# A change to a kernel

A Trainium2 kernel in raw Bass. Each change is traced through the code before it is run; then its result is given, and at the end why.

## The inputs

From the reference program:

~~~python
D_MODEL = 1024
BATCH = 1
SEQ = 256
DEPTH = 2
GRID_W = 64
CTX_LEN = 256
EPS = 1e-6
N_MOD = 6
HEAD_DIM = 64
N_Q_HEADS = 8
N_KV_HEADS = 2
Q_PER_KV = N_Q_HEADS // N_KV_HEADS
WINDOW = 128
ATTN_BLOCK = 128
BAND = 3 * ATTN_BLOCK
ROPE_BASE = 10000.0
FNET_GROUPS = 4
FNET_GROUP_DIM = 128
FNET_WIDTH = FNET_GROUPS * FNET_GROUP_DIM
HYENA_WIDTH = 512
HYENA_ORDER = 2
SHORT_CONV = 3
FILTER_EMB = 33
FILTER_BANDS = (FILTER_EMB - 1) // 2
FILTER_HIDDEN = 64
DECAY_TARGET = 1e-2
FAST_DECAY_PCT = 0.3
SLOW_DECAY_PCT = 1.5
ATTN_WIDTH = N_Q_HEADS * HEAD_DIM
KV_WIDTH = N_KV_HEADS * HEAD_DIM
N_BRANCHES = 3
Q_OFF = 0
K_OFF = Q_OFF + ATTN_WIDTH
V_OFF = K_OFF + KV_WIDTH
F_OFF = V_OFF + KV_WIDTH
H_OFF = F_OFF + FNET_WIDTH
G_OFF = H_OFF + (HYENA_ORDER + 1) * HYENA_WIDTH
IN_WIDTH = G_OFF + N_BRANCHES * D_MODEL
N_EXPERTS = 16
N_GROUPS = 4
EXPERTS_PER_GROUP = N_EXPERTS // N_GROUPS
TOP_K = 2
EXPERT_FF = 1024
EXPERT_BLOCK = 128
~~~

The reference program's inputs, by name, type and shape:

~~~text
x: float32 [1, 256, 1024]
c: float32 [1, 1024]
ctx: float32 [1, 256, 1024]
c_ctx: float32 [1024]
w_mod: float32 [2, 1024, 6144]
b_mod: float32 [2, 6144]
norm_mix: float32 [2, 1024]
norm_ffn: float32 [2, 1024]
w_in: float32 [2, 1024, 5888]
attn_sink: float32 [2, 8]
conv_w: float32 [2, 3, 1536]
conv_b: float32 [2, 1536]
filt_w1: float32 [2, 33, 64]
filt_b1: float32 [2, 64]
filt_freq: float32 [2, 64]
filt_w2: float32 [2, 64, 64]
filt_b2: float32 [2, 64]
filt_w3: float32 [2, 64, 2048]
hyena_bias: float32 [2, 2, 512]
w_branch_attn: float32 [2, 512, 1024]
w_branch_fnet: float32 [2, 512, 1024]
w_branch_hyena: float32 [2, 512, 1024]
w_out: float32 [2, 1024, 1024]
w_router: float32 [1024, 16]
b_router: float32 [16]
w_exp_gate: float32 [2, 16, 1024, 1024]
w_exp_up: float32 [2, 16, 1024, 1024]
w_exp_down: float32 [2, 16, 1024, 1024]
norm_final: float32 [1024]
~~~

## The kernel

This version passes the check below. Parts that the changes do not touch are left out, as marked.

~~~python
from contextlib import ExitStack
import numpy as np
import concourse.bass as bass
from concourse import mybir
F32 = mybir.dt.float32
F32R = mybir.dt.float32r
I32 = mybir.dt.int32
ALU = mybir.AluOpType
ACT = mybir.ActivationFunctionType
AX = mybir.AxisListType
P = 128
D = 1024
KB = D // P
SEQ = 256
DEPTH = 2
# ... lines 16 to 20 left out
HY = 512
CH = 512
# ... lines 23 to 47 left out
K_ID, K_TRI, K_ONE = 0, 128, 256
# ... lines 49 to 51 left out
K_MASK = K_ROPE + 2 * 4 * HD
K_EXP = K_MASK + 2 * 512
# ... lines 54 to 59 stand in the diff
    return [tb for tb in range(4) if tb not in tokens_of(l)]
def early_blocks(l):
# ... lines 62 to 65 left out
    T = tokens_of(l)
    out = [("row", 0), ("row", 1)] if l == 0 else [("row", 0)]
    for tb in T:
# ... lines 69 to 83 left out
def plan_jobs(l):
    T = tokens_of(l)
    S = list(range(len(T) // 2))
# ... lines 87 to 96 left out
        for tb in T:
            job("act", "in", l, c, tb)
        for tb in late_rows(l) if c == "x2" else ():
            for half in range(2):
                job("dve", "hT", l, 0, tb, half)
    for tb in T:
        job("act", "in", l, "q", tb)
    for tb in range(4):
        job("act", "in", l, "kv", tb)
    for tb in T:
        job("act", "in", l, "f", tb)
    for tb in range(4):
        job("act", "kT", l, tb)
    for tb in T:
# ... lines 111 to 136 left out
    for tb in T:
# ... lines 138 to 145 left out
    for tb in T:
        for half in range(2):
# ... lines 148 to 172 left out
GROUPS = [(l, part) for l in range(DEPTH) for part in range(3)]
# ... lines 174 to 189 left out
ADDED = {}
for _u in range(2 * KB, 6 * KB):
# ... lines 192 to 198 stand in the diff
    def by_block(a):
        return a.reshape(2, P, -1).transpose(1, 0, 2).reshape(P, -1)
# ... lines 201 to 207 left out
    half = np.pi * (np.outer(255 - 2 * p, 2 * freq + 1) % 2048) / 1024
# ... lines 209 to 213 left out
    for i, at in enumerate((t // 64, t % 64)):
# ... lines 215 to 227 left out
def hybrid_kernel(nc, A, out):
    jobs = [(("fc",), "dve")]
# ... lines 230 to 235 stand in the diff
        jobs += plan_jobs(l)
    order = [n for n, _ in jobs]
    taker = dict(jobs)
    DONE = {n: i + 1 for i, n in enumerate(order)}
    TAKEN, seen = {}, {"act": 0, "dve": 0}
    for n in order:
        seen[taker[n]] += 1
        TAKEN[n] = seen[taker[n]]
# ... lines 244 to 264 left out
        for key, _, _ in mix[n_mix:until]:
# ... lines 266 to 275 left out
    with ctx:
# ... lines 277 to 294 left out
        ones = const[:, K_ONE:K_ONE + P]
# ... lines 296 to 303 left out
        def lent(a, n):
            return ring[:, M + a:M + a + n]
        z = lent(0, 6144).rearrange("p (t c n) -> p t c n", t=4, c=3)
        hT_flat = hT[:, :, :].rearrange("p k n -> p (k n)")
        filt_pm = [[lent(at, 2048).rearrange("p (s t n) -> p s t n", s=2, t=2) for at in (at0, at1)]
                   for at0, at1 in ((0, 3072), (8192, 10240))]
        filt_abs = [[[a.rearrange("p (t n) -> p t n", t=2) for a in two] for two in layer]
                    for layer in (((lent(8704, 1024), lent(2048, 1024)), (lent(9728, 1024), lent(5120, 1024))),
                                  ((hT_flat[:, 2048:3072], hT_flat[:, 0:1024]),
                                   (hT_flat[:, 3072:4096], hT_flat[:, 1024:2048])))]
# ... lines 314 to 320 stand in the diff
        hid = [a.rearrange("p (i n) -> p i n", i=4) for a in (lent(11264, 1024), mixed[:, 2560:3584])]
        pq = lent(11264, 1024).rearrange("p (i n) -> p i n", i=2)
# ... lines 323 to 328 left out
        rnorm = [[filt_abs[0][0][0][:, 1, :], mixed[:, 2560:3072]], [filt_abs[1][0][0][:, 1, :], lent(0, 512)]]
# ... lines 330 to 333 left out
        A_bc, B_bc = scale_shift[:, :, 0, :], scale_shift[:, :, 1, :]
# ... lines 335 to 337 left out
        hrow = work[:, 6144:8192].rearrange("p (i n) -> p i n", i=2)
# ... lines 339 to 416 left out
        tok_no = sb("tok_no", [P, 4])
        most = sb("most", [P, 1], I32)
# ... lines 419 to 425 stand in the diff
        ys_dram = nc.dram_tensor("ys_dram", (P * NE, D), F32, kind="Internal").ap()
        ys_over = [nc.dram_tensor(f"ys_over{l}", (P * NE * OVER_BLOCKS[l], D), F32, kind="Internal").ap()
                   for l in range(DEPTH)]
        h2_of = [nc.dram_tensor(f"h2_dram{l}", (P * len(tokens_of(l)), D), F32, kind="Internal").ap() for l in range(DEPTH)]
        row_tok_of = [nc.dram_tensor(f"row_tok{l}", (P * ROWS_PER_PART, 1), I32, kind="Internal").ap()
# ... lines 431 to 437 left out
        unit_loaded = [sem(f"unit_loaded{i}") for i in range(KB)]
        ride_loaded = [sem(f"ride_loaded{i}") for i in range(3)]
        unit_used = sem("unit_used")
# ... lines 441 to 443 left out
        mod_made = sem("mod_made")
        mm_done = sem("mm_done")
        act_took = sem("act_took")
        dve_took = sem("dve_took")
# ... lines 448 to 452 left out
        ab_loaded = sem("ab_loaded")
        g_loaded = sem("g_loaded")
        squared = sem("squared")
# ... lines 456 to 464 left out
        spec_stored = [sem(f"spec_stored{i}") for i in range(2)]
        spec_loaded = sem("spec_loaded")
        x_loaded = sem("x_loaded")
# ... lines 468 to 478 left out
        ab_second = sem("ab_second")
# ... lines 480 to 489 left out
        conv_done = sem("conv_done")
        spec_ready = sem("spec_ready")
# ... lines 492 to 531 left out
                                                  "st", "got", "pace")} for l in range(DEPTH)]
        ctx.enter_context(nc.allow_non_contiguous_dma(reason="small vectors laid along the partitions"))
# ... lines 534 to 540 stand in the diff
            if g == 1:
                return lent(11264, CH), lent(11264 + CH, CH)
            at = 2048 if g else 4608
            return mixed[:, at:at + CH], mixed[:, at + CH:at + 2 * CH]
        def unit_at(u):
            if u < KB:
                return unit_first[u], unit_loaded[u], 16
            i = unit_buffer(u)
            return unit_ride[i], ride_loaded[i], 16 * (UNITS_IN[i].index(u) + 1)
        def unit_src(u):
            l, part = GROUPS[u // KB]
# ... lines 552 to 604 left out
        def _(sp):
# ... lines 606 to 609 left out
            def conv_weights(l, c):
                if c == 2:
                    sp.wait_ge(conv_done, 3 * T_BEFORE[l] + len(tokens_of(l)))
                w, loaded = conv_w[c % 2], convw_loaded[c % 2]
# ... lines 614 to 629 left out
            for dst, src in filter_weights(0):
                sp.dma_start(dst, src).then_inc(filt_loaded[0], 16)
            for to, w in tap_weights(0):
                sp.dma_start(to, w).then_inc(taps_loaded[0], 16)
            for u in range(KB):
                dst, loaded, _ = unit_at(u)
                sp.dma_start(dst, unit_src(u)).then_inc(loaded, 16)
                if u == 2:
                    sp.dma_start(const[:, 0:K_HY], const_rows[:, 0:K_HY]).then_inc(const_loaded, 16)
            owner[3] = (unit_used, 1)
            n = 0
            for l in range(DEPTH):
                until = layer_start[l + 1] if l + 1 < DEPTH else len(mix)
                while n < until:
# ... lines 644 to 650 left out
                    for half in range(2):
                        wait_place(2 * s + half)
                        part = slice(half * k2, (half + 1) * k2)
                        if key[0] == "b" and key[2] == 0:
                            for g in range(NKV):
                                heads = src[:, 2 * k2 * g + half * k2:2 * k2 * g + (half + 1) * k2, :]
                                sp.dma_start(dst[g * HD:(g + 1) * HD, part, :], heads).then_inc(slot_loaded[2 * s + half], 16)
                        else:
                            sp.dma_start(dst[:, part, :], src[:, part, :]).then_inc(slot_loaded[2 * s + half], 16)
# ... lines 660 to 663 left out
                    if key[0] == "in":
                        seqs = range(len(tokens_of(l)) // 2)
                        if key[2] == "x1":
                            sp.wait_ge(mm_done, DONE[("hT", l, 0, 0, 0)])
                            if l == 0:
# ... lines 669 to 676 stand in the diff
                        elif key[2] == "x2" and not late_rows(l):
                            for s in seqs[1:]:
                                conv_rows(l, 0, s)
                            conv_weights(l, 2)
                        elif key[2] in ("q", "kv") and not late_rows(l):
# ... lines 682 to 687 left out
                def load(e, p):
                    i = position(e, p) % N_RAW
                    if isinstance(e, int) and e == 0 and p < N_RAW:
                        wait_place(i)
                        if i // 2 == 2:
                            sp.wait_ge(mm_done, DONE[("o", l, 1, tokens_of(l)[-1])])
                    else:
                        sp.wait_ge(lo_done, ready_at(e, p) + (l * PER_LAYER - N_RAW))
# ... lines 696 to 709 left out
                sp.wait_ge(dve_took, TAKEN[("tot", l)])
                busiest = sp.value_load(most[0:1, 0:1], min_val=0, max_val=512)
                with sp.If(busiest > P):
                    sp.wait_ge(w_used, (l + 1) * PER_LAYER)
                    if l + 1 == DEPTH:
                        for k in range(2):
                            sp.wait_ge(got_loaded[k], 32 * (l + 1))
# ... lines 717 to 735 left out
        def _(pool):
# ... lines 737 to 744 left out
            def bias_rows(g):
                l, part = GROUPS[g]
# ... lines 747 to 755 left out
            def store_group(g):
                l, part = GROUPS[g]
                pool.wait_ge(mod_made, g + 1)
                for j in range(4):
                    c = 4 * part + j
                    pool.dma_start(mod_dram[l, :, c // 2, (c % 2) * CH:(c % 2 + 1) * CH],
                                   group_stage(g)[0][32 * j:32 * j + 2, :]).then_inc(mod_stored, 16)
            def load_unit(u):
                dst, loaded, _ = unit_at(u)
                earlier = UNITS_IN[unit_buffer(u)]
                before = earlier[earlier.index(u) - 1] if u > earlier[0] else 0
                if before >= (KB if u < 5 * KB else 5 * KB):
                    if before < 2 * KB:
                        pool.wait_ge(unit_used, before + 1)
                    else:
                        pool.wait_ge(unit_added, ADDED[before])
                pool.dma_start(dst, unit_src(u)).then_inc(loaded, 16)
# ... lines 773 to 778 left out
            for r in (0, HALF_ROWS):
                pool.dma_start(hp_dram[:, r, :], zeros).then_inc(zero_stored, 16)
# ... lines 781 to 816 stand in the diff
                    for u in range(KB, KB + 2):
                        load_unit(u)
# ... lines 819 to 834 left out
                pool.wait_ge(y_ready, 2 * (T_BEFORE[l] + len(T)))
# ... lines 836 to 851 left out
                pool.dma_start(x[:, 0:2, :], x_src.rearrange("(t p) n -> p t n", p=P)).then_inc(x_loaded, 16)
                if len(T) > 2:
                    pool.dma_start(x[:, 2:4, :], A["ctx"][0].rearrange("(t p) n -> p t n", p=P)).then_inc(x_loaded, 16)
# ... lines 855 to 876 left out
                first_rows = row_tok_of[l][0:P * NE, :].rearrange("(p m) o -> p (m o)", p=P)
# ... lines 878 to 990 left out
        def _(act):
            took = [0]
            def take(name):
                assert taker[name] == "act" and TAKEN[name] == took[0] + 1, name
                took[0] += 1
                act.wait_ge(mm_done, DONE[name])
                return bank[(DONE[name] - 1) % N_BANK]
# ... lines 998 to 1007 left out
            def squares(ph, tbs, ready):
                for k, tb in enumerate(tbs):
                    ready(k)
                    dump = [hrow[:, i, :] for i in range(2)]
                    if k >= len(dump):
                        act.wait_ge(squared, SQUARES[ph] + k + 1 - len(dump))
                    nc.scalar.activation(dump[k % len(dump)], x[:, tb, :], ACT.Square,
                                         accum_out=stat[:, 0, k:k + 1]).then_inc(squared, 1)
            def square_of(ph, k, tb, out):
                nc.scalar.activation(out, x[:, tb, :], ACT.Square, accum_out=stat[:, 0, k:k + 1]).then_inc(squared, 1)
            def root(ph, at, nt, n=0):
                act.wait_ge(var_ready, ROOTS[ph] + n + 1)
                nc.scalar.activation(stat[:, 2, at:at + nt], stat[:, 1, at:at + nt], ACT.Sqrt).then_inc(root_ready, 1)
            def split_high(key):
                c = SPLIT_NO[key]
                s, v = slot_at[key]
                for q in range(4):
                    act.wait_ge(slot_loaded[2 * s + q // 2], v)
                    if c == 0:
                        act.wait_ge(unit_used, KB)
                    elif key[0] == "o" and key[2] == 1:
                        T = tokens_of(key[1])
                        act.wait_ge(dve_took, TAKEN[("b", key[1], 2, q // 2, T[min(2 * (q % 2) + 1, len(T) - 1)])])
                    else:
                        if q < 3:
                            act.wait_ge(split_used, 3 * (c - 1) + q + 1)
                        else:
                            act.wait_ge(mm_done, DONE[SPLIT[c - 1][1]])
                    cols, n = quarter(key, q)
                    nc.scalar.activation(high_of(key, q)[:, 0:n], ring[:, cols], ACT.Copy).then_inc(split_hi, 1)
                    yield
# ... lines 1039 to 1043 left out
            def transposed(l, tb):
                for half in range(2):
                    b = take(("hT", l, 1, tb, half))
                    nc.scalar.activation(hT[:, 4 * half:4 * half + 4, tb * P:(tb + 1) * P],
                                         b[:, :].rearrange("p (k n) -> p k n", k=4), ACT.Copy)\
                        .then_inc(act_took, 1)
            def logits(l, tb):
                b = take(("r", l, tb))
                nc.scalar.activation(rt[:, 0, tb * NE:(tb + 1) * NE], b[:, 0:NE], ACT.Copy).then_inc(act_took, 1)
# ... lines 1053 to 1059 left out
            def filter_step(l, g):
# ... lines 1061 to 1064 left out
                if g in (2, 3):
                    o = g - 2
                    for sign in (1, 0):
                        for tt in range(2):
                            act.wait_ge(dve_took, TAKEN[("f3", l, o, sign, tt)])
                            nc.scalar.activation(filt_abs[l][o][sign][:, tt, :], filt_pm[l][o][:, sign, tt, :], ACT.Abs)\
                                .then_inc(diff_abs, 1)
                if g in (5, 7):
                    o = g // 7
                    b = take(("fr", l, o))
                    nc.scalar.activation(rnorm[l][o], b[:, :], ACT.Copy).then_inc(act_took, 1)
            for kind, *what in OPENING:
# ... lines 1077 to 1087 stand in the diff
                def rows_high(tb):
                    for half in range(2):
# ... lines 1090 to 1095 stand in the diff
                    act.wait_ge(combined, T_BEFORE[l - 1] + tb + 1)
# ... lines 1097 to 1104 stand in the diff
                    for k, tb in enumerate(T):
                        if k == begin:
                            for _ in range(3):
                                next(ahead)
# ... lines 1109 to 1115 left out
                        nc.scalar.activation(hstage[:, i % 2, :], b[:, :], ACT.Copy).then_inc(act_took, 1)
                        act.wait_ge(act_took, took[0])
# ... lines 1118 to 1135 left out
                for tb in T:
                    b = take(("in", l, "q", tb))
                    if tb < 2:
                        nc.scalar.activation(qrow[:, tb, :], b[:, :], ACT.Copy).then_inc(act_took, 1)
                    else:
                        nc.scalar.activation(qrow[:, tb, :].rearrange("p (j g d) -> p g j d", g=2, j=4),
                                             b[:, :].rearrange("p (g j d) -> p g j d", g=2, j=4), ACT.Copy,
                                             scale=HD ** -0.5).then_inc(act_took, 1)
# ... lines 1144 to 1199 left out
                S = len(T) // 2
# ... lines 1201 to 1260 left out
                loaded = base_loads[l]
                Wb = l * PER_LAYER
                def high(e, p):
# ... lines 1264 to 1380 left out
        def _(dve):
            steps = [0]
            took = [0]
            def link(ins):
                steps[0] += 1
                ins.then_inc(dve_step, 1)
                dve.wait_ge(dve_step, steps[0])
            def take(name):
                assert taker[name] == "dve" and TAKEN[name] == took[0] + 1, name
                took[0] += 1
                dve.wait_ge(mm_done, DONE[name])
                return bank[(DONE[name] - 1) % N_BANK]
            def TT(o, a, b, op):
                return nc.vector.tensor_tensor(o, a, b, op)
            def modulation(g):
                part = GROUPS[g][1]
# ... lines 1397 to 1409 left out
            def add_unit(l, br, kind, q):
# ... lines 1411 to 1414 left out
                src, loaded, v = unit_at(u)
# ... lines 1416 to 1428 left out
            def hidden_layer(l, n):
# ... lines 1430 to 1436 left out
                dve.wait_ge(dve_took, took[0])
# ... lines 1438 to 1459 left out
            def tap_norm(l, o):
                b = take(("fn", l, o))
                nc.vector.reciprocal(rcol[l][:, o, :], b[:, 0:4]).then_inc(dve_took, 1)
                dve.wait_ge(dve_took, took[0])
                TT(norm_at[l][o], ident.unsqueeze(1).broadcast_to([P, 4, P]),
                   rcol[l][:, o, :].unsqueeze(2).broadcast_to([P, 4, P]), ALU.mult).then_inc(norm_spread, 1)
            def modulated(row, k, tb):
                link(nc.vector.scalar_tensor_tensor(out=row, in0=x[:, tb, :], scalar=stat[:, 3, k:k + 1],
                                                    in1=A_bc[:, tb // 2, :], op0=ALU.mult, op1=ALU.mult))
# ... lines 1469 to 1495 stand in the diff
                elif g in (2, 3):
                    for _ in taps(l, g - 2):
                        pass
                elif g in (4, 6):
                    tap_norm(l, g // 6)
                else:
                    tap_spectra(l, g // 7)
            def inverse_rms(ph, at, nt, n=0):
                cols = slice(at, at + nt)
                s0, s1, s2, s3, s4 = (stat[:, i, cols] for i in range(5))
                dve.wait_ge(squared, SQUARES[ph] + at + nt)
                nc.vector.tensor_scalar(s1, s0, 1.0 / D, EPS, ALU.mult, ALU.add).then_inc(var_ready, 1)
                dve.wait_ge(root_ready, ROOTS[ph] + n + 1)
                link(nc.vector.reciprocal(s3, s2))
                link(TT(s4, s3, s3, ALU.mult))
                link(TT(s4, s4, s1, ALU.mult))
                link(nc.vector.tensor_scalar(s4, s4, -0.5, 1.5, ALU.mult, ALU.add))
                link(TT(s3, s3, s4, ALU.mult))
            def split_low(key):
                for q in range(4):
                    dve.wait_ge(split_hi, 4 * SPLIT_NO[key] + q + 1)
# ... lines 1517 to 1529 stand in the diff
            nc.vector.tensor_copy(fcol, b[:, 0:3 * DEPTH].rearrange("p (i l) -> p l i", l=DEPTH)).then_inc(dve_took, 1)
            dve.wait_ge(dve_took, took[0])
# ... lines 1532 to 1540 stand in the diff
                    modulation(*what)
            dve.wait_ge(small_loaded, N_SMALL)
            link(nc.vector.tensor_copy(tok_no[:, :], tok_id[:, :]))
            def low_parts(l, tb, half, name, lo, in_sem, v):
                b = take(name)
                dve.wait_ge(in_sem, v)
                TT(lo[:, tb, 4 * half:4 * half + 4, :], back_to_front(b, tb),
                   hT_hi[:, 4 * half:4 * half + 4, tb * P:(tb + 1) * P].bitcast(F32), ALU.subtract).then_inc(dve_took, 1)
            def low_rows(l, tb):
                if l and tb < 2:
                    dve.wait_ge(x_stored[tb], 16)
# ... lines 1552 to 1573 stand in the diff
                for tb in late_rows(l):
                    next(low)
                    dve.wait_ge(mm_done, DONE[("hT", l, 0, tb - 2, 1)])
                    modulated(hrow[:, tb % 2, :], tb, tb)
# ... lines 1578 to 1583 left out
            def combine_last(l, k, tb):
# ... lines 1585 to 1589 left out
                dve.wait_ge(combined, T_BEFORE[l] + k + 1)
            def combine(l, k, tb):
# ... lines 1592 to 1594 left out
                dve.wait_ge(scaled, T_BEFORE[l] + k + 1)
# ... lines 1596 to 1600 left out
                dve.wait_ge(combined, T_BEFORE[l] + k + 1)
            def rotate(row, tb, nh, j):
# ... lines 1603 to 1608 left out
                TT(t0, row.rearrange("p (h d) -> p h d", h=nh), cos, ALU.mult).then_inc(dve_step, 1)
# ... lines 1610 to 1620 left out
            for l in range(DEPTH):
# ... lines 1622 to 1691 left out
                else:
# ... lines 1693 to 1702 left out
                    for c, name in ((1, "q"), (2, "kv")):
                        conv = convolve(c)
                        low = split_low(("in", l, name))
                        for k in range(nt):
                            next(low)
                            if c == 2 and k == nt - 1:
                                next(ahead)
                            next(conv)
                    turn_queries(ahead)
# ... lines 1712 to 1717 stand in the diff
                link(nc.vector.tensor_scalar(minus_sink, sink[:, l, :], -1.0, None, ALU.mult))
                def heads_of(a, j):
# ... lines 1720 to 1728 left out
                for i in range(len(pairs) + 3):
                    if i < len(pairs):
# ... lines 1731 to 1740 left out
                        dve.wait_ge(dve_took, took[0])
# ... lines 1742 to 1750 left out
                dve.wait_ge(dve_took, took[0])
# ... lines 1752 to 1754 left out
                S = nt // 2
                def weigh_spectrum(o, s):
                    for half in range(2):
# ... lines 1758 to 1764 left out
                        dve.wait_ge(dve_took, took[0])
                        ui = take(("u", l, o, s, (FI0, FI1)[half]))
                        link(TT(hy_tmp[:, 0, :], ui[:, :], im, ALU.mult))
                        TT(hy_tmp[:, 1, :], ui[:, :], re, ALU.mult).then_inc(dve_took, 1)
# ... lines 1769 to 1775 stand in the diff
                    y0, y1 = z[:, 2 * s, 0, :], z[:, 2 * s + 1, 0, :]
                    gate0, gate1 = z[:, 2 * s, 1 + o, :], z[:, 2 * s + 1, 1 + o, :]
                    dve.wait_ge(act_took, TAKEN[("c", l, o, s, 1)])
                    b = take(("c", l, o, s, 0))
                    link(TT(h0, b[:, :], odd, ALU.add))
                    TT(h1, b[:, :], odd, ALU.subtract).then_inc(dve_took, 1)
                    dve.wait_ge(dve_took, took[0])
                    if o == 0:
# ... lines 1784 to 1786 left out
                        TT(y1, h0, h1, ALU.subtract).then_inc(y_ready, 1)
# ... lines 1788 to 1790 left out
                    dve.wait_ge(y_ready, 2 * T_BEFORE[l] + 2 * (o * S + s + 1))
# ... lines 1792 to 1801 left out
                for br in range(3):
# ... lines 1803 to 1810 left out
                    TT(branch_lo[br][:, :, 0:w], branch_T[br][:, :, 0:w], branch_hi[:, :, 0:w].bitcast(F32),
                       ALU.subtract).then_inc(branch_low, 1)
# ... lines 1813 to 1820 left out
                    for n in range(2):
# ... lines 1822 to 1827 left out
                        for tb in T:
# ... lines 1829 to 1832 left out
                            dve.wait_ge(act_took, TAKEN[g])
                            gb = gate_half[n][:, tb, :]
                            m = merged[:, tb, n * CH:(n + 1) * CH]
                            if br == 0:
                                TT(m, b[:, :], gb, ALU.mult).then_inc(dve_took, 1)
                                dve.wait_ge(dve_took, took[0])
                                continue
                            TT(merge_tmp, b[:, :], gb, ALU.mult).then_inc(dve_took, 1)
                            dve.wait_ge(dve_took, took[0])
# ... lines 1842 to 1844 left out
                            else:
                                ins.then_inc(merged_ready, 1)
                                dve.wait_ge(merged_ready, 2 * T_BEFORE[l] + n * nt + T.index(tb) + 1)
# ... lines 1848 to 1858 left out
                dve.wait_ge(x_loaded, (64, 80)[l])
                for k, tb in enumerate(T):
                    for n in range(2):
                        b = take(("o", l, n, tb))
                        link(TT(out_tmp, b[:, :], G_bc[:, tb // 2, n * CH:(n + 1) * CH], ALU.mult))
                        xt = x[:, tb, n * CH:(n + 1) * CH]
                        TT(xt, xt, out_tmp, ALU.add).then_inc(dve_took, 1)
# ... lines 1866 to 1872 stand in the diff
                    return rt[:, i, 0:w16]
                def r4(i):
# ... lines 1875 to 1882 left out
                def low(e, p):
                    pos = position(e, p)
                    dve.wait_ge(hi_done, ready_at(e, p) + Wb)
                    TT(w_lo[:, pos % N_SPLIT, :], raw(pos % N_RAW), w_hi[:, pos % N_SPLIT, :].bitcast(F32),
                       ALU.subtract).then_inc(lo_done, 1)
# ... lines 1888 to 2005 left out
                def low_of(bk, hi, lo, half, par, made, out_sem, v):
                    dve.wait_ge(made, v)
                    part = slice(4 * half, 4 * half + 4)
# ... lines 2009 to 2055 left out
                dve.wait_ge(dve_took, TAKEN[("tot", l)])
# ... lines 2057 to 2071 left out
                if l + 1 < DEPTH:
# ... lines 2073 to 2076 left out
                    for _ in made:
                        pass
                    filter_step(l + 1, 3)
                    filter_step(l + 1, 4)
                    for k in range(2):
                        combine(l, k, T[k])
# ... lines 2083 to 2089 stand in the diff
                    for k, tb in enumerate(T):
                        add_last(l, k, tb)
# ... lines 2092 to 2099 left out
        def _(pe):
            at = [0]
            def begin(*name):
                i = at[0]
                assert order[i] == name, (order[i], name)
                if i >= N_BANK:
                    old = order[i - N_BANK]
                    pe.wait_ge(act_took if taker[old] == "act" else dve_took, TAKEN[old])
                at[0] += 1
                return bank[i % N_BANK]
            def mm(o, a, b, first, last):
                return nc.tensor.matmul(o, a, b, start=first, stop=last)
# ... lines 2112 to 2119 left out
            def modulation():
# ... lines 2121 to 2123 left out
                src, loaded, v = unit_at(u)
                if u == 0:
                    pe.wait_ge(c_ready, 1)
                if k == 0 and g:
                    pe.wait_ge(mod_made, g)
# ... lines 2129 to 2161 left out
            def tap_spectra(l, o):
                for k, (blk, sign) in enumerate(((FR0, 0), (FR1, 0), (FI0, 1), (FI1, 1))):
                    if k == spread_at(l):
                        pe.wait_ge(norm_spread, 2 * l + o + 1)
                        b = begin("fr", l, o)
                        mm(b[:, :], ones, norm_at[l][o].rearrange("p j n -> p (j n)"), True, True).then_inc(mm_done, 1)
                    b = begin("fk", l, o, k)
                    if l in FOLDED:
                        mm(b[:, :], dft[:, k % 2, (FR0, FI0)[k // 2], :], filt_pm[l][o][:, k // 2, k % 2, :], True, True)\
                            .then_inc(mm_done, 1)
                        continue
                    for tt in range(2):
                        ins = mm(b[:, :], dft[:, tt, blk, :], filt_pm[l][o][:, sign, tt, :], tt == 0, tt == 1)
                    ins.then_inc(mm_done, 1)
            def filter_step(l, g):
                if g == 0:
# ... lines 2178 to 2181 left out
                    mm(b[0:64, 0:SEQ], w1[l], feats[l], True, True).then_inc(mm_done, 1)
                elif g == 1:
# ... lines 2184 to 2187 left out
                    mm(b[:, 0:SEQ], w2[l], hid[l][0:64, 2, :], True, True).then_inc(mm_done, 1)
# ... lines 2189 to 2194 left out
                else:
                    tap_spectra(l, g // 7)
            pe.wait_ge(fcol_loaded, 16 * 7)
            b = begin("fc")
            mm(b[:, 0:3 * DEPTH], frows.rearrange("p h n -> p (h n)"), frow_id, True, True).then_inc(mm_done, 1)
            for kind, *what in OPENING:
                if kind == "unit":
# ... lines 2202 to 2207 stand in the diff
                nt = len(T)
                Lb = NE * l
# ... lines 2210 to 2213 left out
                def turn_row(p, k, tb, row):
                    for half in range(2):
# ... lines 2216 to 2219 left out
                        turn(b, row[:, half * 512:(half + 1) * 512], 4).then_inc(mm_done, 1)
# ... lines 2221 to 2313 left out
                for i in range(len(pairs) + 3):
# ... lines 2315 to 2330 left out
                    if i >= 3:
                        tb, j = pairs[i - 3]
                        kb = range(4) if tb < 2 else range(2, 4)
                        pe.wait_ge(act_took, TAKEN[("pt", l, tb, j, 1)])
# ... lines 2335 to 2342 left out
                pe.wait_ge(conv_done, 3 * (T_BEFORE[l] + nt))
                def spectrum(o, s):
                    for blk in (FR0, FI0, FR1, FI1):
                        b = begin("u", l, o, s, blk)
                        if o and blk == FR0:
                            if nt == 2:
                                keep_busy(b, 8)
                            pe.wait_ge(y_ready, 2 * T_BEFORE[l] + 2 * s + 1)
                        if o and blk == FI0:
                            pe.wait_ge(y_ready, 2 * T_BEFORE[l] + 2 * (s + 1))
                        mm(b[:, :], to_freq[:, blk, :], z[:, 2 * s + blk // 2, 0, :], True, True).then_inc(mm_done, 1)
                def halves(o, s):
# ... lines 2355 to 2361 stand in the diff
                        ins.then_inc(mm_done, 1)
                def first_gate(tb):
                    b = begin("g", l, 0, 0, tb)
# ... lines 2365 to 2374 left out
                def turn_y(tb, b):
                    pe.wait_ge(y_ready, 2 * T_BEFORE[l] + nt + T.index(tb) + 1)
# ... lines 2377 to 2620 left out
    for half, pos in ((0, t // 64), (1, t % 64)):
# ... lines 2622 to 2670 left out
~~~

## The check

Each version is built for the chip and then run in the instruction-level simulator with its race detector on. The run must end, and the outputs must be finite and agree with the reference within bounds. A version can fail by a data race, a semaphore race, a deadlock, NaN or inf, wrong values, a read of memory that it has not written, or a refusal by the build. The simulator fills memory that was never written with NaN and refuses most reads of bytes that still belong to an earlier tile. The race detector takes semaphore waits and drains, with what follows from them, as order. Queue order serves between TensorE's matmuls and transposes, except in the row-tile case below; on another engine it does not order a compute instruction's write after an earlier compute instruction's read, whatever the distance. It also counts as data races, when nothing orders them, two engines on one PSUM bank and 32-partition quadrant, reads included; two matmuls from different row tiles of one tiling mode into one bank and quadrant; and two Pool instructions in which different Q7 cores both read or both write the same 16 partitions, the cores being counted from each operand's start partition. A wait on an engine's compute instruction covers its earlier compute instructions. Most reads of SBUF or PSUM bytes last written under another tensor's name are refused, padding included.

## Change 1, to the kernel above

~~~diff
--- before.py
+++ after.py
@@ -54,6 +54,7 @@
 K_END = K_EXP + 64
 FR0, FR1, FI0, FI1 = range(4)
 FOLDED = (0,)
+FOLDS = 4
 def tokens_of(l):
     return [0, 1, 2, 3] if l < DEPTH - 1 else [0, 1]
 def late_rows(l):
@@ -192,7 +193,7 @@
     ADDED[_u] = ADDED.get(_u - 1, 0) + VECTORS[_u // KB]
 OPENING = [("filter", 0, 0), ("filter", 0, 1), ("unit", 0), ("filter", 0, 2), ("unit", 1), ("unit", 2), ("filter", 0, 3),
            ("unit", 3), ("unit", 4), ("filter", 0, 4), ("unit", 5), ("filter", 0, 6), ("unit", 6), ("unit", 7),
-           ("group", 0), ("filter", 0, 5), ("filter", 0, 7)]
+           ("group", 0), ("filter", 0, 5), ("spread",), ("filter", 0, 7)]
 def mirrored_constants():
     p, t, f = np.arange(P), np.arange(SEQ), np.arange(SEQ)
     held = np.concatenate([t[:P], t[:P - 1:-1]])
@@ -230,6 +231,8 @@
     for kind, *what in OPENING:
         if kind == "filter":
             jobs += [(n, filter_taker(n)) for n in filter_jobs(*what)]
+        elif kind == "spread":
+            jobs += [(("bc", j), "act") for j in range(4)]
     for l in range(DEPTH):
         for g in range(FILTER_STEPS if l else 0):
             jobs += [(n, filter_taker(n)) for n in filter_jobs(l, g)]
@@ -314,7 +317,7 @@
         merged = lent(0, 4096).rearrange("p (t n) -> p t n", t=4)
         spectra = lent(6144, 4096).rearrange("p (o b n) -> p o b n", o=2, b=4)
         made_spectra = [spectra, mixed[:, 0:4096].rearrange("p (o b n) -> p o b n", o=2, b=4)]
-        hstages = [lent(at, 1024).rearrange("p (i n) -> p i n", i=2) for at in (6144, 4096)]
+        hstages = [lent(at, 1024).rearrange("p (i n) -> p i n", i=2) for at in (10240, 4096)]
         gate_half = [lent(at, 2048).rearrange("p (t n) -> p t n", t=4) for at in (10240, 8192)]
         merge_tmp = lent(7168, 512)
         out_tmp = lent(7680, 512)
@@ -419,7 +422,7 @@
         pace = fcol[:, 0, 0:2]
         idx_beyond = c_raw[:, 0, :].rearrange("p (i t) -> p i t", i=2).bitcast(I32)
         const_rows, four_rows = (nc.inline_tensor(a, name=n).ap() for n, a in mirrored_constants().items())
-        spec_dram = nc.dram_tensor("spec_dram", (DEPTH, P, 2 * 4 * HY), F32, kind="Internal").ap()
+        spec_dram = nc.dram_tensor("spec_dram", (P, 2 * 4 * HY), F32, kind="Internal").ap()
         x_dram = nc.dram_tensor("x_dram", (P * 2, D), F32, kind="Internal").ap()
         mod_dram = nc.dram_tensor("mod_dram", (DEPTH, 2, 6, D), F32, kind="Internal").ap()
         hp_dram = nc.dram_tensor("hp_dram", (DEPTH * 2, 2 * HALF_ROWS, 3 * HY), F32, kind="Internal").ap()
@@ -534,7 +537,7 @@
         block = ctx.enter_context(nc.Block())
         T_BEFORE = [0, 4]
         SQUARES = [0, 4, 8, 12, 14]
-        ROOTS = [0, 1, 5, 7, 9]
+        ROOTS = [0, 2, 6, 8, 10]
         ROWS_AT = {(0, 0): 0, (0, 1): 4, (1, 0): 8, (1, 1): 12}
         N_SMALL = 16 * 4
         def group_stage(g):
@@ -669,8 +672,8 @@
                                 sp.wait_ge(mod_stored, 64)
                                 sp.wait_ge(zero_stored, 64)
                             conv_weights(l, 0)
-                            for o in range(2):
-                                sp.wait_ge(spec_stored[o], 16 * (l + 1))
+                            for o in () if l in FOLDED else range(2):
+                                sp.wait_ge(spec_stored[o], 16)
                             conv_weights(l, 1)
                             if not late_rows(l):
                                 conv_rows(l, 0, 0)
@@ -781,36 +784,40 @@
             for l in range(DEPTH):
                 pool.dma_start(row_tok_of[l].rearrange("(p m) o -> p (m o)", p=P), zero_i).then_inc(zero_stored, 16)
             pool.wait_ge(zero_stored, 16 * 4)
+            pool.wait_ge(unit_loaded[5], 16)
+            pool.dma_start(x[:, 0:2, :], A["x"][0].rearrange("(t p) n -> p t n", p=P)).then_inc(x_loaded, 16)
             pool.wait_ge(unit_loaded[6], 16)
-            pool.dma_start(x[:, 0:2, :], A["x"][0].rearrange("(t p) n -> p t n", p=P)).then_inc(x_loaded, 16)
+            pool.wait_ge(x_loaded, 16)
             pool.dma_start(x[:, 2:4, :], A["ctx"][0].rearrange("(t p) n -> p t n", p=P)).then_inc(x_loaded, 16)
             store_group(0)
             pool.wait_ge(mod_stored, 64)
-            for seq, loaded in ((0, ab_loaded), (1, ab_second)):
-                pool.dma_start(A_bc[:, seq, :], mod_dram[0, seq, 1, :].partition_broadcast(P)).then_inc(loaded, 16)
-                pool.dma_start(B_bc[:, seq, :], mod_dram[0, seq, 0, :].partition_broadcast(P)).then_inc(loaded, 16)
+            pool.dma_start(A_bc[:, 1, :], mod_dram[0, 1, 1, :].partition_broadcast(P)).then_inc(ab_second, 16)
+            pool.dma_start(B_bc[:, 1, :], mod_dram[0, 1, 0, :].partition_broadcast(P)).then_inc(ab_second, 16)
             def add_bias(l):
-                pool.wait_ge(spec_loaded, 16 * (l + 1))
+                if l in FOLDED:
+                    pool.wait_ge(spec_ready, FOLDS)
+                else:
+                    pool.wait_ge(spec_loaded, 16)
                 for o in range(2):
                     bias = A["hyena_bias"][l, o].partition_broadcast(P).unsqueeze(1).broadcast_to([P, 2, HY])
                     pool.dma_start(spectra[:, o, 0:2, :], bias, accum_op=ALU.add).then_inc(bias_added, 16)
             def store_spectra(l):
                 for o in range(2):
                     pool.wait_ge(dve_took, TAKEN[("fk", l, o, 3)])
-                    pool.dma_start(spec_dram[l, :, o * 4 * HY:(o + 1) * 4 * HY],
+                    pool.dma_start(spec_dram[:, o * 4 * HY:(o + 1) * 4 * HY],
                                    made_spectra[l][:, o, :, :].rearrange("p b n -> p (b n)")).then_inc(spec_stored[o], 16)
             pool.dma_start(const[:, K_HY:], const_rows[:, K_HY:]).then_inc(const_rest, 16)
-            store_spectra(0)
             for l in range(DEPTH):
                 T = tokens_of(l)
                 Lb = NE * l
                 pool.wait_ge(mm_done, DONE[("hT", l, 0, 3, 1)])
                 pool.dma_start(four_d[:, 0:2 * P], A["k_four"][:, 1024:1280]).then_inc(four_loaded, 16)
                 pool.dma_start(four, four_rows).then_inc(four_loaded, 16)
-                pool.wait_ge(conv_done, 3 * (T_BEFORE[l] + len(T)))
-                for o in range(2):
-                    pool.wait_ge(spec_stored[o], 16 * (l + 1))
-                pool.dma_start(spectra.rearrange("p o b n -> p (o b n)"), spec_dram[l]).then_inc(spec_loaded, 16)
+                if l not in FOLDED:
+                    pool.wait_ge(conv_done, 3 * (T_BEFORE[l] + len(T)))
+                    for o in range(2):
+                        pool.wait_ge(spec_stored[o], 16)
+                    pool.dma_start(spectra.rearrange("p o b n -> p (o b n)"), spec_dram).then_inc(spec_loaded, 16)
                 g1 = UNITS_BEFORE[l + 2] // KB
                 pool.wait_ge(mm_done, DONE[("qT", l, T[-1])])
                 if l == 0:
@@ -1077,11 +1084,22 @@
                 if kind == "filter":
                     filter_step(*what)
                     if what == [0, 5]:
-                        squares(0, range(4), lambda k: act.wait_ge(x_loaded, 32))
-                        root(0, 0, 4)
+                        squares(0, range(2), lambda k: act.wait_ge(x_loaded, 16))
                     if what == [0, 7]:
-                        for _ in split_high(("in", 0, "v")):
-                            pass
+                        high = split_high(("in", 0, "v"))
+                        for _ in range(2):
+                            next(high)
+                        act.wait_ge(unit_used, KB)
+                        act.wait_ge(x_loaded, 32)
+                        for tb in (2, 3):
+                            square_of(0, tb, tb, hT_flat[:, tb * D:(tb + 1) * D])
+                        act.wait_ge(squared, 4)
+                elif kind == "spread":
+                    for j in range(4):
+                        b = take(("bc", j))
+                        to = (B_bc, A_bc)[j // 2][:, 0, (j % 2) * CH:(j % 2 + 1) * CH]
+                        nc.scalar.activation(to, b[:, :], ACT.Copy).then_inc(act_took, 1)
+                    root(0, 0, 2)
             for l in range(DEPTH):
                 T = tokens_of(l)
                 Lb = NE * l
@@ -1090,6 +1108,10 @@
                         high_parts(l, tb, half, ("hT", l, 0, tb, half), hT_high)
                 for tb in T:
                     rows_high(tb)
+                    if (l, tb) == (0, 0):
+                        for _ in high:
+                            pass
+                        root(0, 2, 2, 1)
                 if late_rows(l):
                     weigh(l - 1, late_rows(l), GOT_LATE[l - 1])
                 def late_square(tb):
@@ -1097,8 +1119,6 @@
                     square_of(2 * l, tb, tb, got_a[:, tb, :])
                 hstage = hstages[l]
                 i = 3 * T_BEFORE[l]
-                if l == 0:
-                    act.wait_ge(spec_stored[0], 16)
                 for c, name in enumerate(("v", "x1", "x2")):
                     ahead = split_high(("in", l, ("x1", "x2", "q")[c]))
                     begin, end = (len(T) - 1, len(T)) if c == 0 else (0, len(T) // 2)
@@ -1469,27 +1489,20 @@
                 TT(row, row, B_bc[:, tb // 2, :], ALU.add).then_inc(rows_ready, 1)
             def tap_spectra(l, o, beside=()):
                 dve.wait_ge(act_took, TAKEN[("fr", l, o)])
-                odd = (lent(11264, HY), lent(HY, HY))[l]
-                for part in range(2) if l in FOLDED else ():
-                    low, high = (made_spectra[l][:, o, 2 * part + i, :] for i in range(2))
-                    b = take(("fk", l, o, 2 * part))
-                    TT(low, b[:, :], rnorm[l][o], ALU.mult).then_inc(dve_took, 1)
-                    dve.wait_ge(dve_took, took[0])
-                    for _ in beside:
-                        break
-                    b = take(("fk", l, o, 2 * part + 1))
-                    link(TT(odd, b[:, :], rnorm[l][o], ALU.mult))
-                    link(TT(high, odd if part else low, low if part else odd, ALU.subtract))
-                    TT(low, low, odd, ALU.add).then_inc(dve_took, 1)
-                    dve.wait_ge(dve_took, took[0])
-                    for _ in beside:
-                        break
-                for k in () if l in FOLDED else range(4):
+                for k in range(4):
                     b = take(("fk", l, o, k))
                     TT(made_spectra[l][:, o, k, :], b[:, :], rnorm[l][o], ALU.mult).then_inc(dve_took, 1)
                     dve.wait_ge(dve_took, took[0])
                     for _ in beside:
                         break
+            def fold_spectra(l):
+                for o in range(2):
+                    for part in range(2):
+                        low, high = (made_spectra[l][:, o, 2 * part + i, :] for i in range(2))
+                        a, b = (high, low) if part else (low, high)
+                        link(TT(high, a, b, ALU.subtract))
+                        nc.vector.scalar_tensor_tensor(out=low, in0=low, scalar=2.0, in1=high, op0=ALU.mult,
+                                                       op1=ALU.add if part else ALU.subtract).then_inc(spec_ready, 1)
             def filter_step(l, g):
                 if g < 2:
                     hidden_layer(l, g)
@@ -1517,13 +1530,6 @@
                     cols, n = quarter(key, q)
                     TT(m_lo[:, cols], ring[:, cols], high_of(key, q)[:, 0:n].bitcast(F32), ALU.subtract).then_inc(split_lo, 1)
                     yield
-            def first_rows(low):
-                next(low)
-                dve.wait_ge(ab_loaded, 32)
-                for tb in range(2):
-                    modulated(hrow[:, tb, :], tb, tb)
-                    yield
-                    yield
             link(nc.vector.memset(side[0:64, :], 1.0))
             link(nc.vector.memset(side[64:P, :], -1.0))
             b = take(("fc",))
@@ -1532,9 +1538,12 @@
             for kind, *what in OPENING:
                 if kind == "filter":
                     if what == [0, 7]:
-                        inverse_rms(0, 0, 4)
+                        inverse_rms(0, 0, 2)
+                        dve.wait_ge(act_took, TAKEN[("bc", 3)])
+                        modulated(hrow[:, 0, :], 0, 0)
                         low = split_low(("in", 0, "v"))
-                        tap_spectra(0, 1, first_rows(low))
+                        next(low)
+                        tap_spectra(0, 1)
                     else:
                         filter_step(*what)
                 elif kind == "group":
@@ -1552,22 +1561,25 @@
                 for half in range(2):
                     low_parts(l, tb, half, ("hT", l, 0, tb, half), hT_lo, hT_high, 8 * l + 2 * tb + half + 1)
             def first_norm(l, low=()):
-                ph = 2 * l
-                dve.wait_ge(ab_loaded, 32 * (ph + 1))
                 T = tokens_of(l)
                 for tb in T:
                     if tb >= 2:
                         dve.wait_ge(mm_done, DONE[("hT", l, 0, tb - 2, 1)])
-                    if l == 0 and tb == 2:
+                    if (l, tb) == (0, 1):
+                        modulated(hrow[:, 1, :], 1, 1)
+                        low_rows(0, 0)
+                        next(low)
+                        next(low)
+                        inverse_rms(0, 2, 2, 1)
                         dve.wait_ge(ab_second, 32)
-                    if l and tb:
-                        low_rows(l, tb - 1)
-                    if tb >= 2 or l and tb:
+                    elif l == 0 and tb:
                         modulated(hrow[:, tb % 2, :], tb, tb)
-                    if l == 0 and tb:
-                        low_rows(l, tb - 1)
                         for _ in low:
                             pass
+                        low_rows(l, tb - 1)
+                    elif tb:
+                        low_rows(l, tb - 1)
+                        modulated(hrow[:, tb % 2, :], tb, tb)
                 low_rows(l, T[-1])
             def late_norm(l, low):
                 inverse_rms(2 * l, 2, 2, 1)
@@ -1712,6 +1724,8 @@
                     turn_keys()
                 for _ in split_low(("g", l, 0, 0)):
                     pass
+                if l in FOLDED:
+                    fold_spectra(l)
                 pairs = head_pairs(l)
                 pb = NH // NKV * T_BEFORE[l]
                 dve.wait_ge(mm_done, DONE[("fy", l, nt // 2 - 1, 3)])
@@ -1769,7 +1783,7 @@
                         dve.wait_ge(dve_took, took[0])
                         link(TT(yr, yr, hy_tmp[:, 0, :], ALU.subtract))
                         TT(yi, yi, hy_tmp[:, 1, :], ALU.add).then_inc(spec_ready, 1)
-                        dve.wait_ge(spec_ready, 2 * (o * S + s) + half + 1 + 2 * T_BEFORE[l])
+                        dve.wait_ge(spec_ready, FOLDS + 2 * (o * S + s) + half + 1 + 2 * T_BEFORE[l])
                 def unfold(o, s):
                     odd = odd_half[:, (o * S + s) % 2, :]
                     h0, h1 = hy_tmp[:, 0, :], hy_tmp[:, 1, :]
@@ -1866,7 +1880,7 @@
                         dve.wait_ge(dve_took, took[0])
                     inverse_rms(2 * l + 1, k, 1, k)
                     if k == 0:
-                        dve.wait_ge(ab_loaded, 32 * (2 * l + 2))
+                        dve.wait_ge(ab_loaded, 32 * (2 * l + 1))
                     modulated(h2row[k], k, tb)
                 w16 = nt * NE
                 def r(i):
@@ -2083,7 +2097,7 @@
                     filter_step(l + 1, 5)
                     filter_step(l + 1, 6)
                     inverse_rms(2 * (l + 1), 0, 2)
-                    dve.wait_ge(ab_loaded, 32 * (2 * (l + 1) + 1))
+                    dve.wait_ge(ab_loaded, 32 * 2 * (l + 1))
                     modulated(hrow[:, 0, :], 0, 0)
                     filter_step(l + 1, 7)
                 else:
@@ -2202,6 +2216,12 @@
                     modulation()
                 elif kind == "filter":
                     filter_step(*what)
+                elif kind == "spread":
+                    pe.wait_ge(mod_made, 1)
+                    for j in range(4):
+                        b = begin("bc", j)
+                        row = slice(32 * j, 32 * j + 1)
+                        mm(b[:, :], ones[row, :], group_stage(0)[0][row, :], True, True).then_inc(mm_done, 1)
             pe.wait_ge(small_loaded, N_SMALL)
             for l in range(DEPTH):
                 T = tokens_of(l)
@@ -2355,7 +2375,7 @@
                     for odd in (1, 0):
                         b = begin("c", l, o, s, odd)
                         if odd:
-                            pe.wait_ge(spec_ready, 2 * T_BEFORE[l] + 2 * (o * (nt // 2) + s + 1))
+                            pe.wait_ge(spec_ready, FOLDS + 2 * T_BEFORE[l] + 2 * (o * (nt // 2) + s + 1))
                         for half in range(2):
                             k = 2 * odd + half
                             ins = mm(b[:, :], from_freq[:, k, :], Yspec[:, s, k, :], half == 0, half == 1)
~~~

### Trace

1. Hunks in order.
   - `FOLDS = 4` is a new constant. OPENING gains `("spread",)`, and four `("bc", j)` jobs taken by ACT enter the bank rotation.
   - `hstages[0]` moves from lent 6144 to 10240. `spec_dram` loses its layer axis. `ROOTS` becomes `[0, 2, 6, 8, 10]`.
   - SP skips the `spec_stored` wait before `conv_weights(0, 1)`.
   - Pool splits the x loads, loads only sequence 1 of `A_bc`/`B_bc`, and neither stores nor reloads layer 0's spectra. `add_bias(0)` waits on `spec_ready`.
   - ACT squares two rows, copies the spread, then splits two quarters, squares rows 2 and 3 into `hT_flat`, and later splits the rest. Its `spec_stored` wait goes.
   - DVE makes raw spectra, folds them later, and reorders the first norm. `ab_loaded` and `spec_ready` thresholds shift. PE gains four K=1 matmuls.

2. Is the spread legal and right? `row = slice(32 * j, 32 * j + 1)` gives partitions 0, 32, 64, 96. lhsT is [1,128], rhs [1,512], and the output is one 2 KiB bank. The four use different row tiles, but each calls `begin`, so consecutive jobs take different banks, and reuse waits on `act_took`. `store_group` puts stage row 32j, sequence 0, at `c // 2` with c = j. So j=0,1 is modulation 0 (B) and j=2,3 is modulation 1 (A), which `(B_bc, A_bc)[j // 2]` matches. PE waits `mod_made >= 1`, as Pool's store does. ACT may read PSUM and write SBUF. It closes.

3. Could the opening hang?
   - ACT: fr 0, squares 0 and 1 after `x_loaded` 16, bc 0..3, then `root(0, 0, 2)` waits `var_ready` 1.
   - DVE: filter 5, `squared` 2, `var_ready` 1, `root_ready` 1, `act_took` for bc 3, `modulated(hrow 0)`, `next(low)` needing `split_hi` 1, then fk.
   - PE issues bc before filter 7, whose fr needs `norm_spread` 2 from filter 6, earlier on DVE. ACT takes fr 1 and makes `split_hi` 1 and 2.

   No cycle forms.

4. The second pair of rows.
   - ACT squares tb 2 and 3 after `x_loaded` 32 and waits `squared` 4. After `rows_high(0)` it makes quarters 2 and 3, then `root(0, 2, 2, 1)` waits `var_ready` 2.
   - DVE at tb=1 modulates row 1, makes `low_rows(0, 0)`, takes q1 and q2 (`split_hi` 3), and raises `var_ready` to 2. `root_ready` reaches 2.
   - At tb=2 it waits for PE's turn of row 0, reuses `hrow` 0 and takes q3. At tb=3 the generator is empty.
   - ROOTS: phase 0 has two roots, phase 1 four (2..5), phase 2 two (6, 7), phase 3 from 8.

   The counts agree.

5. The squares' dumps: `hT_flat[:, 2048:4096]` is written after `unit_used >= KB`, so the first units' readers are done. Later ACT writes follow `act.wait_ge(squared, 4)`. `hrow` 0 and 1 were dumped by ACT, and DVE waits `squared` 2 before writing them. No fault here.

6. The fold. Part 0: high = L−O, low = 2L−(L−O) = L+O. Part 1: high = O−L, low = 2L+(O−L) = L+O. These equal the removed forms. `link` orders the read of high, and four STTs raise `spec_ready` to 4. Weigh counts for layer 0 run to 4+8 and layer 1 starts at FOLDS+8, matching both edited waits. Pool's bias waits for 4, hence for every fold. Where `add_bias` is called is left out.

7. `ab_loaded`: layer 0 no longer adds 32 for the first norm. The later uses want 32, 64 and 96, and the edits give `32*(2*0+1)`, `32*2`, `32*(2*1+1)`. The wait dropped from `first_norm` in layer 1 is preceded by the 64 wait before `modulated(hrow 0)`. `ab_second` guards sequence 1. Consistent.

8. Do layer 0's spectra survive at lent 6144..10240? `hstage` now occupies 10240..11264, clear of it. `gate_half[0]` starts there too, but PE's gate matmuls follow `conv_done` for all blocks, and hence the stores of `hstage`. `filt_abs[0][1][0]` covers 9728..10752, but its last reader is fr 1, which ACT took. Printed buffers do not clobber.

9. The removed SP wait: `for o in () if l in FOLDED else range(2)`. What did it order? In layer 0, `spec_stored[1]` implied `TAKEN[("fk", 0, 1, 3)]`, the end of `tap_spectra(0, 1)` on DVE. That code reads `rnorm[0][1]`, which is `mixed[:, 2560:3072]`, not the ring. What remains in this branch ahead of `conv_weights(0, 1)` is `mm_done` for `("hT", 0, 0, 0, 0)`, `mod_stored` 64 and `zero_stored`.

10. Does that `mm_done` imply the rnorm reads are over? DVE now runs `modulated(hrow[:, 0, :], 0, 0)` before `tap_spectra(0, 1)`. PE issues filter 7's five jobs, then hT. Its `begin` waits only for the job N_BANK back; with eight banks that is bc 1. So hT 0 can finish while DVE still multiplies fk 0..3 by `rnorm[0][1]`. Nothing printed orders SP's DMA after those reads.

11. Where is `conv_w[1]`? Its definition is left out. The position of the wait tells something: it stands after `conv_weights(l, 0)` and before `conv_weights(l, 1)`, and it is kept for layer 1, whose spectra lie in `mixed[:, 0:4096]`. In layer 1 no `conv_rows` follows it at this point, because `late_rows(1)` exists. So the second weight buffer appears to lie in `mixed` 0..4096. `mod_stored` ahead of `conv_weights(0, 0)` suggests that the first covers the group stage at 4608..5632. Buffers of 3·512 columns ending at 5632 and 4096 would put `conv_w[1]` at 2560..4096, over `rnorm[0][1]`. That is an inference, not a printed address.

12. If instead `conv_w[1]` lay in the ring's spectra, dropping the wait would let it overwrite live spectra, which is again unordered. Only a place outside both `mixed` 2560..3072 and the ring's spectra escapes.

13. Weighing: the counts, the fold and the handshakes hold, so deadlock and wrong arithmetic are unlikely. The weakest place is the SP load of `conv_w[1]` against DVE's reads of `rnorm[0][1]`, whose only order ran through the removed store. The forecast is a data race there, with real doubt because the address is unseen.

Verdict before the run: it fails with a data race (chance of passing: 42 in 100).

### Result

The version passed the check. It also gave the right result on a Trainium2 chip.

## Why change 1 passed

A near version failed with a semaphore race:

~~~text
SemaphoreRace: Activation (I-1498) waits for semaphore $152 x_loaded >= 16, which can be met by Pool (I-766) (incremented it to 16) and also by Pool (I-768) (incremented it to 32): on hardware the wait may pass after either.
~~~

From that version to this one:

~~~diff
--- before.py
+++ after.py
@@ -673,5 +673,5 @@
                                 sp.wait_ge(zero_stored, 64)
                             conv_weights(l, 0)
-                            for o in range(2):
+                            for o in () if l in FOLDED else range(2):
                                 sp.wait_ge(spec_stored[o], 16)
                             conv_weights(l, 1)
@@ -788,4 +788,5 @@
             pool.dma_start(x[:, 0:2, :], A["x"][0].rearrange("(t p) n -> p t n", p=P)).then_inc(x_loaded, 16)
             pool.wait_ge(unit_loaded[6], 16)
+            pool.wait_ge(x_loaded, 16)
             pool.dma_start(x[:, 2:4, :], A["ctx"][0].rearrange("(t p) n -> p t n", p=P)).then_inc(x_loaded, 16)
             store_group(0)
@@ -1093,5 +1094,5 @@
                         for tb in (2, 3):
                             square_of(0, tb, tb, hT_flat[:, tb * D:(tb + 1) * D])
-                        root(0, 2, 2, 1)
+                        act.wait_ge(squared, 4)
                 elif kind == "spread":
                     for j in range(4):
@@ -1111,4 +1112,5 @@
                         for _ in high:
                             pass
+                        root(0, 2, 2, 1)
                 if late_rows(l):
                     weigh(l - 1, late_rows(l), GOT_LATE[l - 1])
~~~

The easiest place to break is `x_loaded`, counted by two separate loads while ACT now starts on the first alone: `squares(0, range(2), lambda k: act.wait_ge(x_loaded, 16))`. Pool loads rows 0 and 1 (0 to 16), then rows 2 and 3 (16 to 32). `pool.wait_ge(x_loaded, 16)` keeps the second DMA from being issued until the first has given its full 16. ACT's wait for 16 therefore means the first load, and its later wait for 32 means both.

The near version lacked that line. Its message names the wait: Activation I-1498 on `x_loaded >= 16`, which Pool I-766 or Pool I-768 could meet. The wait on `unit_loaded[6]` between the loads says nothing about `x_loaded`.

The rule is in the message, and the Trainium skill's DMA page gives the chip's side: engines finish independently, so with two DMAs in flight on one semaphore, early increments of the second can fill the count while the first is still landing. ACT could then square rows not yet loaded.

The kernel before the change waited for 32, the total of both loads, so which finished first did not matter. This version passed in the simulator and gave the right result on the chip.

The trace in hindsight. Steps 11 to 13 went wrong. From the positions of waits they derived an address for `conv_w[1]`, over `rnorm[0][1]`, and forecast a race on it. Nothing printed gives that address, and the pass shows no such race; whether the buffers are disjoint or ordered otherwise is not shown. Step 10's eight banks were likewise assumed.

Step 9 asked only what the removed `spec_stored` wait had ordered. It did not draw the consequence of what step 1 had noted: `store_spectra(0)` is removed too, so no printed line increments `spec_stored` for layer 0. Kept, `sp.wait_ge(spec_stored[o], 16)` would likely have left SP waiting with layer 0 unfinished (not run to that end). `for o in () if l in FOLDED else range(2)` is thus a needed partner of the removed store.

Step 3 used "after `x_loaded` 16" without asking which DMA could supply the 16. Step 1 noted the split load but not `pool.wait_ge(x_loaded, 16)`, the line that answers it.

To carry over. When a change lowers a wait to part of a DMA semaphore's total, check that the next DMA on that semaphore is issued only after the earlier one's full count. When a store is removed, check that every wait that counted its increment goes with it or is lowered.
